# A change to a kernel

A Trainium2 kernel in Tile for eight cores. Each change is traced through the code before it is run; then its result is given, and at the end why.

## The inputs

From the reference program:

~~~python
D_MODEL = 1024
BATCH = 1
SEQ = 1024
DEPTH = 1
N_ATT_HEADS = 8
ATT_HEAD_DIM = 64
ATT_WIDTH = N_ATT_HEADS * ATT_HEAD_DIM
KV_LATENT = 128
IDX_HEADS = 4
IDX_DIM = 64
TOPK_MAX = 256
Q_BLOCK = 128
N_MLP_GROUPS = 8
MLP_GROUP_DIM = 64
MLP_WIDTH = N_MLP_GROUPS * MLP_GROUP_DIM
CHUNK = 128
MIX_WIDTH = ATT_WIDTH + MLP_WIDTH
D_FF = 2816
DEEPNORM_ALPHA = float((2 * DEPTH) ** 0.25)
DEEPNORM_BETA = float((8 * DEPTH) ** -0.25)
LN_EPS = 1e-5
IN_COLS = ATT_WIDTH + KV_LATENT + IDX_HEADS * IDX_DIM + IDX_DIM + IDX_HEADS + 2 * MLP_WIDTH
SPLITS = tuple(np.cumsum([ATT_WIDTH, KV_LATENT, IDX_HEADS * IDX_DIM, IDX_DIM, IDX_HEADS]).tolist())
kernel_name = "hybrid_dsa_gmlp_macaron_deepnorm"
_first_inputs = setup_float32
_narrow_inputs = setup_float32
~~~

The reference program's inputs, by name, type and shape, before any split over the cores:

~~~text
x: bfloat16 [1, 1024, 1024]
ffn1_w1: bfloat16 [1, 1024, 2816]
ffn1_w3: bfloat16 [1, 1024, 2816]
ffn1_w2: bfloat16 [1, 2816, 1024]
ln1_g: bfloat16 [1, 1024]
ln1_b: bfloat16 [1, 1024]
w_in: bfloat16 [1, 1024, 1988]
kv_norm_g: bfloat16 [1, 128]
w_uk: bfloat16 [1, 8, 128, 64]
w_uv: bfloat16 [1, 8, 128, 64]
gmlp_ln_g: bfloat16 [1, 512]
gmlp_ln_b: bfloat16 [1, 512]
gmlp_ws: bfloat16 [1, 8, 128, 128]
gmlp_bs: bfloat16 [1, 8, 128]
w_out: bfloat16 [1, 1024, 1024]
ln2_g: bfloat16 [1, 1024]
ln2_b: bfloat16 [1, 1024]
ffn2_w1: bfloat16 [1, 1024, 2816]
ffn2_w3: bfloat16 [1, 1024, 2816]
ffn2_w2: bfloat16 [1, 2816, 1024]
ln3_g: bfloat16 [1, 1024]
ln3_b: bfloat16 [1, 1024]
~~~

## The kernel

This version passes the check below.

~~~python
import numpy as np
from concourse import mybir
import concourse.bass as bass
from concourse.libnrt import PhysicalAddress, get_dma_mask_from_physical, logical_to_physical_core_id
F32 = mybir.dt.float32
F16 = mybir.dt.float16
BF = mybir.dt.bfloat16
A = mybir.AluOpType
AF = mybir.ActivationFunctionType
POOL = mybir.EngineType.Pool
GROUP = [list(range(8))]
ALPHA = 2.0 ** 0.25
EPS = 1e-5
NIT = 12
BIG = 16384.0
TIE = 2.0 ** -12
S1 = 16.0
S2 = 64.0
SM = 16.0 * ALPHA
def input_shard_spec():
    return {
        "x": (None, ("core_a", "core_b"), None),
        "ffn1_w1": (None, None, "hbm"),
        "ffn1_w3": (None, None, "hbm"),
        "ffn1_w2": (None, "hbm", None),
    }
def kernel(tc, ins, outs):
    nc = tc.nc
    V, S, G, PE, SP = nc.vector, nc.scalar, nc.gpsimd, nc.tensor, nc.sync
    x = ins["x"][0]
    from contextlib import ExitStack
    with ExitStack() as es:
        C = es.enter_context(tc.sbuf_pool(name="const", bufs=1))
        W = es.enter_context(tc.sbuf_pool(name="wts", bufs=11))
        B = es.enter_context(tc.sbuf_pool(name="work", bufs=1))
        R2 = es.enter_context(tc.sbuf_pool(name="rot", bufs=2))
        P1 = es.enter_context(tc.psum_pool(name="one", bufs=4))
        P2 = es.enter_context(tc.psum_pool(name="two", bufs=2))
        def one(dt=F32, shape=(128, 512)):
            return P1.tile(list(shape), dt, name="one", tag="one")
        def two():
            return P2.tile([128, 1024], F32, name="two", tag="two")
        def chunk():
            return W.tile([128, 4096], BF, name="wchunk", tag="wchunk")
        def after(inst, dep):
            tc.add_manual_dep(inst.ins, dep.ins.name, mybir.DependencyInfo(mybir.DependencyClass.Sync, mybir.DependencyReason.DATA),
                              reason="keep the exchange's DMA window clear")
        rbuf = [C.tile([128, 512], F32, name="rbuf%d" % i) for i in range(2)]
        ki_all = C.tile([128, 8, 128], F16, name="ki_all")
        c_all = C.tile([128, 8, 256], F16, name="c_all")
        OUT = ((0, 256), (256, 384), (640, 384))
        yP = [C.tile([128, 8, n], BF, name="yP%d" % a) for a, n in OUT]
        cc = es.enter_context(tc.collective(
            replica_groups=GROUP,
            shared_outs=[rbuf[0][:], rbuf[1][:], ki_all[:], c_all[:]] + [y[:] for y in yP], sems=7))
        es.enter_context(tc.manual_schedule())
        xin = B.tile([128, 2048], BF, name="xin", tag="u")
        for i in range(2):
            SP.dma_start(out=xin[:, i * 1024:(i + 1) * 1024], in_=x[i * 128:(i + 1) * 128, :])
        w1v = ins["ffn1_w1"][0].rearrange("(k p) f -> p k f", p=128)
        w3v = ins["ffn1_w3"][0].rearrange("(k p) f -> p k f", p=128)
        w2v = ins["ffn1_w2"][0].rearrange("(t p) d -> p t d", p=128)
        NF1 = 11
        w1c, w3c, w2c = [], [], []
        for c0 in range(0, NF1, 4):
            n = min(4, NF1 - c0)
            t1, t3 = chunk(), chunk()
            v1 = t1[:].rearrange("p (k f) -> p k f", k=8)
            v3 = t3[:].rearrange("p (k f) -> p k f", k=8)
            step = 2 if c0 == 0 else n
            for s in range(0, n, step):
                m = min(step, n - s)
                a, b = (c0 + s) * 128, (c0 + s + m) * 128
                SP.dma_start(out=v1[:, :, s * 128:(s + m) * 128], in_=w1v[:, :, a:b])
                SP.dma_start(out=v3[:, :, s * 128:(s + m) * 128], in_=w3v[:, :, a:b])
            w1c.append(v1)
            w3c.append(v3)
        lnb = {}
        for nm in ("ln1_b", "ln2_b"):
            lnb[nm] = C.tile([8, 128], BF, name="rows_" + nm)
            SP.dma_start(out=lnb[nm][:], in_=ins[nm][0].rearrange("(k p) -> k p", p=128))
        wuk_n = C.tile([128, 8, 64], BF, name="wuk_n")
        SP.dma_start(out=wuk_n[:], in_=ins["w_uk"][0].rearrange("h c d -> c h d"))
        ws_n = C.tile([128, 8, 128], BF, name="ws_n")
        SP.dma_start(out=ws_n[:], in_=ins["gmlp_ws"][0].rearrange("g t s -> t g s"))
        for c0 in range(0, NF1, 4):
            n = min(4, NF1 - c0)
            t = chunk()
            v = t[:].rearrange("p (t d) -> p t d", t=4)
            SP.dma_start(out=v[:, 0:n, :], in_=w2v[:, c0:c0 + n, :])
            w2c.append(v)
        def bc_tile(nm, n):
            t = C.tile([128, n], BF, name="bc_" + nm, tag="bc_" + nm.replace("ln3", "ln1"))
            i = SP.dma_start(out=t[:], in_=ins[nm].broadcast_to([128, n]))
            return t, i
        win = ins["w_in"][0].rearrange("(k p) f -> p k f", p=128)
        def load_win(a, b):
            t = chunk()
            v = t[:].rearrange("p (k f) -> p k f", k=8)
            return v, SP.dma_start(out=v[:, :, 0:b - a], in_=win[:, :, a:b])
        wI, _ = load_win(512, 964)
        kvg, _ = bc_tile("kv_norm_g", 128)
        ones_h = C.tile([128, 128], F16, name="ones_h")
        idh = C.tile([128, 128], F16, name="idh")
        idb = C.tile([128, 128], BF, name="idb")
        G.memset(ones_h[:], 1.0)
        G.affine_select(out=idh[:], in_=ones_h[:], pattern=[[-1, 128]], base=0, channel_multiplier=1,
                        compare_op=A.is_equal, fill=0.0)
        V.tensor_copy(idb[:], idh[:])
        gpid = G.partition_id()
        tab = nc.inline_tensor(np.arange(1024, dtype=np.float32).reshape(1024, 1), name="qpos_table")
        qpos = C.tile([128, 1], F32, name="qpos")
        G.dma_start(out=qpos[:], in_=tab[bass.ds(gpid * 128, 128), :])
        jj = B.tile([128, 1024], F32, name="jj", tag="t4a")
        G.iota(jj[:], pattern=[[1, 1024]], base=0, channel_multiplier=0, allow_small_or_imprecise_dtypes=True)
        bsel = C.tile([8, 512], BF, name="bsel")
        G.memset(bsel[:], 1.0)
        G.affine_select(out=bsel[:], in_=bsel[:], pattern=[[1, 512]], base=0, channel_multiplier=-64,
                        compare_op=A.is_ge, fill=0.0)
        G.affine_select(out=bsel[:], in_=bsel[:], pattern=[[-1, 512]], base=63, channel_multiplier=64,
                        compare_op=A.is_ge, fill=0.0)
        rsel = C.tile([8, 1024], BF, name="rsel")
        G.memset(rsel[:], 1.0)
        G.affine_select(out=rsel[:], in_=rsel[:], pattern=[[1, 1024]], base=0, channel_multiplier=-128,
                        compare_op=A.is_ge, fill=0.0)
        G.affine_select(out=rsel[:], in_=rsel[:], pattern=[[-1, 1024]], base=127, channel_multiplier=128,
                        compare_op=A.is_ge, fill=0.0)
        idr = C.tile([128, 128], F16, name="idr")
        V.tensor_scalar(out=idr[:], in0=idh[:], scalar1=ALPHA / SM, scalar2=None, op0=A.mult)
        mhalf = C.tile([128, 1], F32, name="mhalf")
        V.memset(mhalf[:], -0.5)
        dum = C.tile([128, 1], F32, name="dum")
        zb = C.tile([128, 512], BF, name="zb")
        V.memset(zb[:], 0.0)
        def warm(n, rhs=None):
            d = one()
            for _ in range(n):
                PE.matmul(d[:], lhsT=idb[:], rhs=zb[:] if rhs is None else rhs, start=True, stop=True)
        warm(4)
        S.activation(out=dum[:], in_=mhalf[:], func=AF.Silu)
        xT = yP[0][:].rearrange("p a b -> p (a b)").rearrange("p (a b) -> p a b", a=8)
        for i in range(2):
            for hf in range(2):
                pt = one(BF, (128, 1024))
                for j in range(4):
                    k = hf * 4 + j
                    PE.transpose(pt[:, j * 128:(j + 1) * 128], xin[:, i * 1024 + k * 128:i * 1024 + (k + 1) * 128], idb[:])
                src = pt[:, 0:512].rearrange("p (k t) -> p k t", k=4)
                dst = xT[:, hf * 4:hf * 4 + 4, i * 128:(i + 1) * 128]
                if hf == 0:
                    S.activation(out=dst, in_=src, func=AF.Copy)
                else:
                    V.tensor_copy(dst, src)
        cm = C.tile([128, 1024], F16, name="cm")
        def mask_tables():
            cmx = B.tile([128, 1024], F32, name="cmx", tag="t4b")
            V.tensor_scalar(out=cmx[:], in0=jj[:], scalar1=qpos[:], scalar2=-40000.0, op0=A.is_gt, op1=A.mult)
            V.scalar_tensor_tensor(out=cm[:], in0=jj[:], scalar=-TIE, in1=cmx[:], op0=A.mult, op1=A.add)
        ta = B.tile([128, NIT, 3], F32, name="ta")
        tb = B.tile([128, NIT + 1, 3], F32, name="tb")
        tw = B.tile([128, NIT, 2], F32, name="tw")
        z3 = B.tile([128, 3], F32, name="z3")
        zm = B.tile([128, 3], F32, name="zm")
        zw = B.tile([128, 3], F32, name="zw")
        V.memset(ta[:], 1e9)
        V.memset(z3[:], 1e9)
        LO, HI, ZW = -BIG - 64.0, BIG + 64.0, 1024 * TIE
        for j, v in enumerate((-ZW / 2 - LO / 2, HI / 2 + ZW / 2, LO / 2)):
            V.memset(zm[:, j:j + 1], v)
        for j, v in enumerate((ZW + LO, HI - ZW, -LO)):
            V.memset(zw[:, j:j + 1], v)
        for i in range(NIT):
            V.memset(tw[:, i, 0:1], 2.0 ** -(i + 1))
            V.memset(tw[:, i, 1:2], -2.0 ** -(i + 1) if i == NIT - 1 else -2.0 ** -(i + 2))
        vpar = V.partition_id() % 2
        hT = yP[2][:].bitcast(F16).rearrange("p a b -> p (a b)")[:, 0:NF1 * 256].rearrange("p (a b) -> p a b", a=NF1)
        for f0 in range(0, NF1, 2):
            n = min(2, NF1 - f0)
            pa, pb = one(), one()
            for wc, ps in ((w1c, pa), (w3c, pb)):
                for j in range(n):
                    f = f0 + j
                    for k in range(8):
                        PE.matmul(ps[:, j * 256:(j + 1) * 256],
                                  lhsT=wc[f // 4][:, k, (f % 4) * 128:(f % 4 + 1) * 128],
                                  rhs=xT[:, k, :], start=(k == 0), stop=(k == 7))
            sl = R2.tile([128, 512], F32, name="silu", tag="p")
            w = n * 256
            S.activation(out=sl[:, :w], in_=pa[:, :w], func=AF.Silu)
            pv3, sv3 = (t[:, :w].rearrange("p (f t) -> p f t", f=n) for t in (pb, sl))
            for i in range(2):
                slot = (vpar if i == 0 else 1 - vpar) * 128
                V.scalar_tensor_tensor(out=hT[:, f0:f0 + n, bass.ds(slot, 128)], in0=pv3[:, :, i * 128:(i + 1) * 128],
                                       scalar=1.0 / S1, in1=sv3[:, :, i * 128:(i + 1) * 128], op0=A.mult, op1=A.mult)
            if f0 == 6:
                mask_tables()
        wukT = C.tile([128, 4, 128], BF, name="wukT")
        pt = one(BF, (128, 1024))
        for j in range(4):
            PE.transpose(pt[:, j * 128:(j + 1) * 128], wuk_n[:, 2 * j:2 * j + 2, :].rearrange("p a d -> p (a d)"), idb[:])
        V.tensor_copy(wukT[:].rearrange("p a b -> p (a b)"), pt[:, 0:512])
        G.affine_select(out=ws_n[:], in_=ws_n[:], pattern=[[0, 8], [-1, 128]], base=0, channel_multiplier=1,
                        compare_op=A.is_ge, fill=0.0)
        wsT = C.tile([128, 8, 128], BF, name="wsT")
        pt = one(BF, (128, 1024))
        for j in range(8):
            PE.transpose(pt[:, j * 128:(j + 1) * 128], ws_n[:, j, :], idb[:])
        V.tensor_copy(wsT[:].rearrange("p a b -> p (a b)"), pt[:])
        PIECES = ((0, 512), (512, 320), (832, 192))
        def ffn_half(y, piece, hv, wcs, nf):
            a, n = piece
            for f in range(nf):
                PE.matmul(y[:, 0:n], lhsT=hv(f),
                          rhs=wcs[f // 4][:, f % 4, a:a + n],
                          start=(f == 0), stop=(f == nf - 1))
        wki2 = C.tile([128, 8, 128], BF, name="wki2")
        for i in range(2):
            V.tensor_copy(wki2[:, :, i * 64:(i + 1) * 64], wI[:, :, 384:448])
        ysend = [B.tile([128, 512], F32, name="ysend%d" % i, tag=("t4a", "sc")[i]) for i in range(2)]
        xr = B.tile([128, 1024], F32, name="xr", tag="t4b")
        for n in range(2):
            yo = one()
            ffn_half(yo, (n * 512, 512), lambda f: hT[:, f, 128:256], w2c, NF1)
            gate0 = S.activation(out=ysend[n][:], in_=yo[:], func=AF.Copy, scale=S1 / (2 * ALPHA))
            if n == 0:
                g1, d = bc_tile("ln1_g", 1024)
                after(d, gate0)
                b1, _ = bc_tile("ln1_b", 1024)
            for arm in tc.SwitchCoreId([POOL], n=128):
                pe = PhysicalAddress.from_phys(arm.pa.phys ^ 1)
                cc.remote_dma(rbuf[n][:], ysend[n][:], remote_sem=cc.sems[5 + n], pid=pe.pnc, routing_id=pe.rid,
                              dma_engine_mask=get_dma_mask_from_physical(arm.pa.phys, pe.phys))
            cc.wait_inc(cc.sems[5 + n], 16, acquire=[rbuf[n][:]])
            V.tensor_tensor(out=xr[:, n * 512:(n + 1) * 512], in0=xin[:, bass.ds(vpar * 1024 + n * 512, 512)],
                                    in1=rbuf[n][:], op=A.add)
        wQ, d = load_win(0, 512)
        after(d, gate0)
        wZ1, _ = load_win(1476, 1988)
        bs_n = C.tile([8, 128], BF, name="bs_n")
        SP.dma_start(out=bs_n[:], in_=ins["gmlp_bs"][0])
        def residual_stats(ps, scale, res, name, pieces):
            u = B.tile([128, 1024], F32, name="u", tag="u")
            st = B.tile([128, len(ps), 6], F32, name="st_" + name)
            for i, (a, n) in enumerate(pieces):
                sl = slice(a, a + n)
                V.scalar_tensor_tensor(out=u[:, sl], in0=ps[i][:, 0:n], scalar=scale, in1=res[:, sl], op0=A.mult, op1=A.add)
                V.bn_stats(out=st[:, i, :], in_=u[:, sl])
            return u, st
        def moments(st, eps, name):
            mv = B.tile([128, 2], F32, name="mv_" + name)
            V.bn_aggr(out=mv[:], in_=st[:].rearrange("p a b -> p (a b)"))
            ve = B.tile([128, 1], F32, name="ve_" + name)
            V.tensor_scalar(out=ve[:], in0=mv[:, 1:2], scalar1=eps, scalar2=None, op0=A.add)
            rs = B.tile([128, 1], F32, name="rs_" + name)
            G.tensor_tensor(out=rs[:], in0=ve[:], in1=mhalf[:], op=A.pow)
            return mv, rs
        def shifts(rows):
            pts = []
            for hf in range(2):
                pt = one()
                PE.matmul(pt[:], lhsT=rows[:], rhs=rsel[:, hf * 512:(hf + 1) * 512], start=True, stop=False)
                pts.append(pt)
            return pts
        def norm_T(halves, mv, rs, g, pts):
            vs, res = [], []
            for i in range(2):
                v = B.tile([128, 512], F16, name="xn%d" % i, tag="xn%d" % i)
                V.scalar_tensor_tensor(out=v[:], in0=halves[i], scalar=mv[:, 0:1], in1=g[:, i * 512:(i + 1) * 512],
                                       op0=A.subtract, op1=A.mult)
                vs.append(v)
            dgr = B.tile([128, 128], F16, name="dgr", tag="dgr")
            S.activation(out=dgr[:], in_=idh[:], func=AF.Copy, scale=rs[:])
            for hf in range(2):
                pt = pts[hf]
                xt = B.tile([128, 4, 128], F16, name="xnT%d" % hf, tag="xnT%d" % hf)
                for j in range(4):
                    PE.matmul(pt[:, j * 128:(j + 1) * 128], lhsT=vs[hf][:, j * 128:(j + 1) * 128], rhs=dgr[:],
                              start=False, stop=(j == 3))
                if hf == 0:
                    S.activation(out=xt[:].rearrange("p a b -> p (a b)"), in_=pt[:], func=AF.Copy)
                else:
                    V.tensor_copy(xt[:].rearrange("p a b -> p (a b)"), pt[:])
                res.append(xt)
            return vs, lambda k: res[k // 4][:, k % 4, :]
        yw = [one() for _ in PIECES]
        for n, pc in enumerate(PIECES):
            ffn_half(yw[n], pc, lambda f: hT[:, f, 0:128], w2c, NF1)
        pts = shifts(lnb["ln1_b"])
        warm(4)
        u1, st1 = residual_stats(yw, S1 / (2 * ALPHA), xr, "l1", PIECES)
        mv1, rs1 = moments(st1, EPS / ALPHA ** 2, "l1")
        xn1, x1T = norm_T([u1[:, 0:512], u1[:, 512:1024]], mv1, rs1, g1, pts)
        pk = one()
        for k in range(8):
            PE.matmul(pk[:, 0:128], lhsT=wki2[:, k, :], rhs=x1T(k), start=(k == 0), stop=(k == 7))
        kib = B.tile([128, 128], F16, name="kib")
        S.activation(out=kib[:], in_=pk[:, 0:128], func=AF.Copy)
        inc = cc.remote_dma_broadcast_einops(ki_all[:], kib[:], remote_sem=cc.sems[0], repeat="R p f -> S p R f")
        cc.wait_inc(cc.sems[0], inc, acquire=[ki_all[:]])
        pc = one()
        for k in range(8):
            PE.matmul(pc[:, 0:128], lhsT=x1T(k), rhs=wI[:, k, 0:128], start=(k == 0), stop=(k == 7))
        for k in range(8):
            PE.matmul(pc[:, 128:132], lhsT=x1T(k), rhs=wI[:, k, 448:452], start=(k == 0), stop=(k == 7))
        sq = B.tile([128, 128], F32, name="sq")
        ssq = B.tile([128, 1], F32, name="ssq")
        S.activation(out=sq[:], in_=pc[:, 0:128], func=AF.Square, accum_out=ssq[:])
        msq = B.tile([128, 1], F32, name="msq")
        V.tensor_scalar(out=msq[:], in0=ssq[:], scalar1=1.0 / 128, scalar2=EPS, op0=A.mult, op1=A.add)
        crs = B.tile([128, 1], F32, name="crs")
        G.tensor_tensor(out=crs[:], in0=msq[:], in1=mhalf[:], op=A.pow)
        wis = B.tile([128, 4], F32, name="wis")
        V.tensor_scalar(out=wis[:], in0=pc[:, 128:132], scalar1=0.5 / 8.0, scalar2=None, op0=A.mult)
        dg = B.tile([128, 4, 128], F16, name="dg")
        cb = B.tile([128, 256], F16, name="cb")
        V.scalar_tensor_tensor(out=cb[:, 0:128], in0=pc[:, 0:128], scalar=crs[:], in1=kvg[:], op0=A.mult, op1=A.mult)
        pq = one()
        for j in range(2):
            for k in range(8):
                PE.matmul(pq[:, j * 128:(j + 1) * 128], lhsT=wI[:, k, 128 + j * 128:256 + j * 128], rhs=x1T(k),
                          start=(k == 0), stop=(k == 7))
        acc2 = [two(), two()]
        acc = [t[:, 0:512] for t in acc2]
        def fill(n):
            for _ in range(n):
                PE.matmul(acc2[0][:, 512:1024], lhsT=idb[:], rhs=zb[:], start=True, stop=True)
        pqq = acc2[1][:, 512:1024]
        def q_part(js):
            for j in js:
                for k in range(8):
                    PE.matmul(pqq[:, j * 128:(j + 1) * 128], lhsT=wQ[:, k, j * 128:(j + 1) * 128], rhs=x1T(k),
                              start=(k == 0), stop=(k == 7))
        q_part((0,))
        pt = one(F16, (128, 1024))
        PE.transpose(pt[:, 0:128], cb[:, 0:128], idh[:])
        V.tensor_copy(cb[:, 128:256], pt[:, 0:128])
        inc = cc.remote_dma_broadcast_einops(c_all[:], cb[:], remote_sem=cc.sems[1], repeat="R p f -> S p R f")
        cc.wait_inc(cc.sems[1], inc, acquire=[c_all[:]])
        for h in range(4):
            gate3 = V.tensor_scalar(out=dg[:, h, :], in0=idh[:], scalar1=wis[:, h:h + 1], scalar2=None, op0=A.mult)
        wZ0, d = load_win(964, 1476)
        after(d, gate3)
        qiT = B.tile([128, 2, 128], F16, name="qiT")
        S.activation(out=qiT[:].rearrange("p a b -> p (a b)"), in_=pq[:, 0:256], func=AF.Copy)
        S.activation(out=dum[:], in_=mhalf[:], func=AF.Gelu_apprx_tanh)
        qT = B.tile([128, 4, 128], F16, name="qT")
        rl = [R2.tile([128, 1024], F16, name="rl%d" % h, tag=("p", "ms")[h % 2]) for h in range(4)]
        def logits(h, n):
            lo = 64 * (h % 2)
            lg = one()
            PE.matmul(lg[:], lhsT=qiT[lo:lo + 64, h // 2, :], rhs=ki_all[lo:lo + 64, 4 * n:4 * n + 4, :],
                      start=True, stop=True)
            if n == 0:
                S.activation(out=rl[h][:, 0:512], in_=lg[:], func=AF.Relu)
            else:
                V.tensor_scalar(out=rl[h][:, 512:1024], in0=lg[:], scalar1=0.0, scalar2=None, op0=A.max)
        def weigh(h):
            for n in (1, 0):
                i = PE.matmul(acc[n], lhsT=dg[:, h, :], rhs=rl[h][:, n * 512:(n + 1) * 512],
                              start=(h == 0), stop=(h == 3))
            return i
        fill(3)
        for h, n in ((0, 0), (1, 1), (0, 1), (1, 0)):
            logits(h, n)
        for n in range(2):
            logits(2, n)
        weigh(0)
        for n in (1, 0):
            logits(3, n)
        for h in range(1, 4):
            gate2 = weigh(h)
        glg, d = bc_tile("gmlp_ln_g", 512)
        after(d, gate2)
        glb, _ = bc_tile("gmlp_ln_b", 512)
        wuv = C.tile([128, 8, 64], BF, name="wuv")
        SP.dma_start(out=wuv[:], in_=ins["w_uv"][0].rearrange("h c d -> c h d"))
        wo_v = ins["w_out"][0].rearrange("(t p) d -> p t d", p=128)
        woc = []
        for i in range(2):
            t = chunk()
            v = t[:].rearrange("p (t d) -> p t d", t=4)
            SP.dma_start(out=v[:], in_=wo_v[:, 4 * i:4 * i + 4, :])
            woc.append(v)
        g2, _ = bc_tile("ln2_g", 1024)
        b2, _ = bc_tile("ln2_b", 1024)
        NF2 = 22
        w1v = ins["ffn2_w1"][0].rearrange("(k p) f -> p k f", p=128)
        w3v = ins["ffn2_w3"][0].rearrange("(k p) f -> p k f", p=128)
        w2v = ins["ffn2_w2"][0].rearrange("(t p) d -> p t d", p=128)
        f1c, f3c, f2c = [], [], []
        for c0 in range(0, NF2, 4):
            n = min(4, NF2 - c0)
            for wv, lst in ((w1v, f1c), (w3v, f3c)):
                t = chunk()
                v = t[:].rearrange("p (k f) -> p k f", k=8)
                SP.dma_start(out=v[:, :, 0:n * 128], in_=wv[:, :, c0 * 128:(c0 + n) * 128])
                lst.append(v)
        for c0 in range(0, NF2, 4):
            n = min(4, NF2 - c0)
            t = chunk()
            v = t[:].rearrange("p (t d) -> p t d", t=4)
            SP.dma_start(out=v[:, 0:n, :], in_=w2v[:, c0:c0 + n, :])
            f2c.append(v)
        g3, _ = bc_tile("ln3_g", 1024)
        b3, _ = bc_tile("ln3_b", 1024)
        ax1 = B.tile([128, 1024], F32, name="ax1", tag="t4b")
        ax16 = B.tile([128, 1024], F16, name="ax16", tag="u")
        def residual2():
            for i in range(2):
                sl = slice(i * 512, (i + 1) * 512)
                S.activation(out=ax1[:, sl], in_=xn1[i][:], func=AF.Copy, scale=rs1[:])
                G.tensor_tensor(out=ax1[:, sl], in0=ax1[:, sl], in1=b1[:, sl], op=A.add)
        am2 = B.tile([128, 2], F32, name="am2")
        for n in (1, 0):
            V.tensor_reduce(out=am2[:, n:n + 1], in_=acc[n], op=A.max, axis=mybir.AxisListType.X,
                            apply_absolute_value=True)
        amax = B.tile([128, 1], F32, name="amax")
        V.tensor_scalar(out=amax[:], in0=am2[:, 0:1], scalar1=am2[:, 1:2], scalar2=1.0 / BIG, op0=A.max, op1=A.mult)
        V.tensor_scalar(out=amax[:], in0=amax[:], scalar1=1e-30, scalar2=None, op0=A.max)
        ainv = B.tile([128, 1], F32, name="ainv")
        V.reciprocal(out=ainv[:], in_=amax[:])
        sn = B.tile([128, 1024], F16, name="sn")
        sn1 = B.tile([128, 512], F16, name="sn1", tag="vl")
        V.scalar_tensor_tensor(out=sn[:, 0:512], in0=acc[0], scalar=ainv[:], in1=cm[:, 0:512], op0=A.mult, op1=A.add)
        S.activation(out=sn1[:], in_=acc[1], func=AF.Copy, scale=ainv[:])
        V.tensor_tensor(out=sn[:, 512:1024], in0=sn1[:], in1=cm[:, 512:1024], op=A.add)
        ug = B.tile([128, 512], F16, name="ug")
        vg = B.tile([128, 512], F32, name="vg", tag="vg")
        vn = B.tile([128, 512], F32, name="vn", tag="vn")
        vl = B.tile([128, 512], F16, name="vl", tag="vl")
        gsum = B.tile([128, 1], F32, name="gsum")
        gssq = B.tile([128, 1], F32, name="gssq")
        gnm = B.tile([128, 1], F32, name="gnm")
        gve = B.tile([128, 1], F32, name="gve")
        grs = B.tile([128, 1], F32, name="grs")
        def gate_part(dst, wz):
            pz = one()
            for k in range(8):
                PE.matmul(pz[:], lhsT=x1T(k), rhs=wz[:, k, :], start=(k == 0), stop=(k == 7))
            if dst is vg:
                S.activation(out=vg[:], in_=pz[:], func=AF.Gelu_apprx_tanh, accum_out=gsum[:])
                G.tensor_scalar(out=gnm[:], in0=gsum[:], scalar1=-1.0 / 512, scalar2=None, op0=A.mult)
                S.activation(out=vn[:], in_=vg[:], func=AF.Square, bias=gnm[:], accum_out=gssq[:])
                G.tensor_scalar(out=gve[:], in0=gssq[:], scalar1=1.0 / 512, scalar2=EPS, op0=A.mult, op1=A.add)
                G.tensor_tensor(out=grs[:], in0=gve[:], in1=mhalf[:], op=A.pow)
                G.tensor_tensor(out=gnm[:], in0=gnm[:], in1=grs[:], op=A.mult)
            else:
                S.activation(out=ug[:], in_=pz[:], func=AF.Gelu_apprx_tanh)
        gate_part(vg, wZ1)
        q_part((1, 2, 3))
        S.activation(out=qT[:].rearrange("p a b -> p (a b)"), in_=pqq, func=AF.Copy)
        pab = two()
        for h in range(8):
            lo = 64 * (h % 2)
            a = lo * 8 + (h // 2) * 128
            PE.matmul(pab[:, a:a + 128], lhsT=wukT[lo:lo + 64, h // 2, :], rhs=qT[lo:lo + 64, h // 2, :],
                      start=True, stop=True)
        S.activation(out=vn[:], in_=vg[:], func=AF.Identity, scale=grs[:], bias=gnm[:])
        G.tensor_tensor(out=vn[:], in0=vn[:], in1=glg[:], op=A.mult)
        G.tensor_tensor(out=vl[:], in0=vn[:], in1=glb[:], op=A.add)
        gate_part(ug, wZ0)
        qab = B.tile([128, 8, 128], F16, name="qab")
        S.activation(out=qab[:].rearrange("p (i r) b -> p r i b", r=2), in_=pab[:].rearrange("p (r i b) -> p r i b", r=2, i=4),
                     func=AF.Copy, scale=0.125)
        S.activation(out=dum[:], in_=mhalf[:], func=AF.Exp)
        scrs = [B.tile([128, 1024], F16, name="scr%d" % i, tag=t) for i, t in ((0, "sc"), (1, "t4a"))]
        scr = scrs[0]
        scr3 = B.tile([128, 3], F32, name="scr3")
        V.tensor_scalar(out=scr[:], in0=sn[:], scalar1=-ZW + TIE / 2, scalar2=0.0, op0=A.is_ge, op1=A.add, accum_out=z3[:, 0:1])
        V.tensor_scalar(out=scrs[1][:], in0=sn[:], scalar1=TIE / 2, scalar2=0.0, op0=A.is_ge, op1=A.add, accum_out=z3[:, 1:2])
        wid = B.tile([128, 1], F32, name="wid")
        scr3b = B.tile([128, 3], F32, name="scr3b")
        V.scalar_tensor_tensor(out=scr3[:], in0=z3[:], scalar=255.5, in1=zm[:], op0=A.is_ge, op1=A.mult,
                               accum_out=tb[:, 0, 1:2])
        V.scalar_tensor_tensor(out=scr3b[:], in0=z3[:], scalar=255.5, in1=zw[:], op0=A.is_ge, op1=A.mult, accum_out=wid[:])
        def probe(i):
            scr = scrs[i % 2]
            V.tensor_scalar(out=scr[:], in0=sn[:], scalar1=tb[:, i, 1:2], scalar2=0.0, op0=A.is_ge, op1=A.add,
                            accum_out=ta[:, i, 0:1])
            if i == 0:
                V.tensor_scalar(out=tb[:, 0:NIT, 0:3:2], in0=tw[:], scalar1=wid[:], scalar2=None, op0=A.mult)
            return V.scalar_tensor_tensor(out=scr3[:], in0=ta[:, i, :], scalar=255.5, in1=tb[:, i, :], op0=A.is_ge, op1=A.mult,
                                          accum_out=tb[:, i + 1, 1:2])
        def paced(dep, n):
            d = one()
            for j in range(n):
                i = PE.matmul(d[:], lhsT=idb[:], rhs=zb[:], start=True, stop=True)
                if j == 0:
                    after(i, dep)
        mb = B.tile([128, 1024], BF, name="mb")
        gmT = B.tile([128, 4, 128], F16, name="gmT")
        def gm_trans():
            pt = one(F16, (128, 1024))
            for j in range(4):
                PE.transpose(pt[:, j * 128:(j + 1) * 128], gm[:, j * 128:(j + 1) * 128], idh[:])
            S.activation(out=gmT[:].rearrange("p a b -> p (a b)"), in_=pt[:, 0:512], func=AF.Copy)
        rsum = B.tile([128, 8], F32, name="rsum")
        rinv = B.tile([128, 8], F32, name="rinv")
        nmx = B.tile([128, 8], F32, name="nmx")
        ss, mss, ps, pTs, pos = ({} for _ in range(5))
        def scores(h):
            s = two()
            for n in range(2):
                PE.matmul(s[:, n * 512:(n + 1) * 512], lhsT=qab[:, h, :], rhs=c_all[:, 4 * n:4 * n + 4, 128:256],
                          start=True, stop=True)
            ss[h] = s
        def maxes(h):
            rowmax(h)
            expo(h)
        def rowmax(h):
            ms = R2.tile([128, 1024], F32, name="ms", tag="ms")
            V.tensor_tensor_reduce(out=ms[:], in0=ss[h][:], in1=mb[:], op0=A.add, op1=A.min, scale=-1.0, scalar=3e38,
                                   accum_out=nmx[:, h:h + 1])
            mss[h] = ms
        def expo(h):
            p = R2.tile([128, 1024], F16, name="p", tag="p")
            S.activation(out=p[:], in_=mss[h][:], func=AF.Exp, scale=-1.0, bias=nmx[:, h:h + 1], accum_out=rsum[:, h:h + 1])
            ps[h] = p
        def part(k):
            return (0, k) if k < 3 else (1, k - 3)
        def trans(h):
            if h == 6:
                pts = [P2.tile([128, 2048], F16, name="two", tag="two") for _ in range(2)]
            else:
                pts = [one(F16, (128, 1024)), one(F16, (128, 1024))]
            for k in range(8):
                t, j = part(k)
                PE.transpose(pts[t][:, j * 128:(j + 1) * 128], ps[h][:, k * 128:(k + 1) * 128], idh[:])
            b = R2.tile([128, 640], F16, name="pTb", tag="pTb")
            a = R2.tile([128, 384], F16, name="pTa", tag="pTa")
            pTs[h] = (a, b, pts)
            trans_out(h)
        def trans_out(h):
            a, b, pts = pTs[h]
            if h == 6:
                V.tensor_copy(a[:], pts[0][:, 0:384])
            else:
                S.activation(out=a[:], in_=pts[0][:, 0:384], func=AF.Copy)
            V.tensor_copy(b[:], pts[1][:, 0:640])
        def values(h):
            if h in (0, 4, 7):
                pos[h] = (one(), h)
            else:
                pos[h] = pos[h - 1]
            po, h0 = pos[h]
            for k in range(8):
                t, j = part(k)
                PE.matmul(po[:, (h - h0) * 128:(h - h0 + 1) * 128], lhsT=c_all[:, k, 0:128],
                          rhs=pTs[h][t][:, j * 128:(j + 1) * 128], start=(k == 0), stop=(k == 7))
        oT = B.tile([128, 8, 128], F16, name="oT")
        att = B.tile([128, 512], F16, name="att")
        attT = {}
        def latent(h0, h1):
            po = pos[h0][0]
            dst, src = oT[:, h0:h1, :].rearrange("p a b -> p (a b)"), po[:, 0:(h1 - h0) * 128]
            if h0 == 4:
                V.tensor_scalar(out=dst, in0=src, scalar1=1.0 / 64, scalar2=None, op0=A.mult)
            else:
                S.activation(out=dst, in_=src, func=AF.Copy, scale=1.0 / 64)
        def uv(pa, h0, h1):
            for h in range(h0, h1):
                PE.matmul(pa[:, (h % 4) * 64:(h % 4 + 1) * 64], lhsT=oT[:, h, :], rhs=wuv[:, h, :], start=True, stop=True)
        def norm(pa, h0, h1):
            n = h1 - h0
            c0 = h0 % 4 * 64
            V.tensor_tensor(out=att[:, h0 * 64:h1 * 64].rearrange("p (h d) -> p h d", h=n),
                            in0=pa[:, c0:c0 + n * 64].rearrange("p (h d) -> p h d", h=n),
                            in1=rinv[:, h0:h1].unsqueeze(2).broadcast_to([128, n, 64]), op=A.mult)
        def recip(h0, h1):
            hs = slice(h0, h1)
            V.tensor_scalar(out=rinv[:, hs], in0=rsum[:, hs], scalar1=SM / 64, scalar2=None, op0=A.mult)
            V.reciprocal(out=rinv[:, hs], in_=rinv[:, hs])
        def turn(j0, j1, on_dve=False):
            pt = one(F16, (128, 1024))
            t = B.tile([128, (j1 - j0) * 128], F16, name="attT%d" % j0)
            for j in range(j0, j1):
                PE.transpose(pt[:, (j - j0) * 128:(j - j0 + 1) * 128], att[:, j * 128:(j + 1) * 128], idh[:])
                attT[j] = t[:, (j - j0) * 128:(j - j0 + 1) * 128]
            if on_dve:
                V.tensor_copy(t[:], pt[:, 0:(j1 - j0) * 128])
            else:
                S.activation(out=t[:], in_=pt[:, 0:(j1 - j0) * 128], func=AF.Copy)
        for i in range(NIT):
            dep = probe(i)
            if i < NIT - 1:
                paced(dep, 2)
            if i == 2:
                pv = one()
                PE.matmul(pv[:], lhsT=bs_n[:], rhs=bsel[:], start=True, stop=False)
                for g in range(8):
                    PE.matmul(pv[:, g * 64:(g + 1) * 64], lhsT=wsT[:, g, :], rhs=vl[:, g * 64:(g + 1) * 64], start=False, stop=(g == 7))
                svs = B.tile([128, 512], F32, name="svs", tag="vg")
                S.activation(out=svs[:], in_=pv[:], func=AF.Copy, scale=1.0 / SM)
                gm = B.tile([128, 512], F16, name="gm", tag="vl")
                G.tensor_tensor(out=gm[:], in0=svs[:], in1=ug[:], op=A.mult)
                residual2()
            if i == 4:
                scores(0)
                scores(1)
            if i == 5:
                gm_trans()
            if i == 7:
                for n in range(2):
                    sl = slice(n * 512, (n + 1) * 512)
                    y = one()
                    for j in range(4):
                        PE.matmul(y[:], lhsT=gmT[:, j, :], rhs=woc[1][:, j, sl], start=(j == 0), stop=(j == 3))
                    gr = B.tile([128, 512], F32, name="gr%d" % n, tag=("vn", "vg")[n])
                    S.activation(out=gr[:], in_=y[:], func=AF.Copy, scale=SM / ALPHA)
                    G.tensor_tensor(out=ax16[:, sl], in0=ax1[:, sl], in1=gr[:], op=A.add)
        V.tensor_scalar(out=mb[:], in0=sn[:], scalar1=tb[:, NIT, 1:2], scalar2=-1e30, op0=A.is_lt, op1=A.mult)
        maxes(0)
        maxes(1)
        HALVES = ((0, 512), (512, 512))
        def out_proj(j):
            for i, (a, n) in enumerate(HALVES):
                PE.matmul(ym[i], lhsT=attT[j], rhs=woc[0][:, j, a:a + n], start=False, stop=False)
        for h in range(7):
            if h + 2 < 8:
                scores(h + 2)
                rowmax(h + 2)
            trans(h)
            if h + 2 < 8:
                expo(h + 2)
            if h > 0:
                values(h - 1)
        latent(0, 4)
        values(6)
        ym = [two()[:, 0:512] for _ in HALVES]
        latent(4, 7)
        recip(0, 7)
        trans(7)
        pa = one()
        uv(pa, 0, 4)
        norm(pa, 0, 4)
        pa = one()
        uv(pa, 4, 7)
        norm(pa, 4, 7)
        values(7)
        recip(7, 8)
        PE.matmul(ym[0], lhsT=idr[:], rhs=ax16[:, 0:512], start=True, stop=False)
        latent(7, 8)
        turn(0, 3)
        pb = one()
        uv(pb, 7, 8)
        norm(pb, 7, 8)
        PE.matmul(ym[1], lhsT=idr[:], rhs=ax16[:, 512:1024], start=True, stop=False)
        out_proj(0)
        turn(3, 4)
        out_proj(1)
        S.activation(out=dum[:], in_=mhalf[:], func=AF.Silu)
        for i, (a, n) in enumerate(HALVES):
            for j in (2, 3):
                PE.matmul(ym[i], lhsT=attT[j], rhs=woc[0][:, j, a:a + n], start=False, stop=(j == 3))
        pts = shifts(lnb["ln2_b"])
        warm(5)
        st2 = B.tile([128, 2, 6], F32, name="st_l2")
        for i in range(2):
            V.bn_stats(out=st2[:, i, :], in_=ym[i])
        mv2, rs2 = moments(st2, EPS / SM ** 2, "l2")
        xn2, x2T = norm_T(ym, mv2, rs2, g2, pts)
        ax2 = B.tile([128, 1024], F32, name="ax2", tag="t4a")
        for i in range(2):
            sl = slice(i * 512, (i + 1) * 512)
            S.activation(out=ax2[:, sl], in_=xn2[i][:], func=AF.Copy, scale=rs2[:])
            G.tensor_tensor(out=ax2[:, sl], in0=ax2[:, sl], in1=b2[:, sl], op=A.add)
        h2 = B.tile([128, NF2, 128], F16, name="h2", tag="hT")
        for f0 in range(0, NF2, 4):
            n = min(4, NF2 - f0)
            pa, pb = one(), one()
            for wc, pp in ((f1c, pa), (f3c, pb)):
                for j in range(n):
                    f = f0 + j
                    for k in range(8):
                        PE.matmul(pp[:, j * 128:(j + 1) * 128], lhsT=wc[f // 4][:, k, (f % 4) * 128:(f % 4 + 1) * 128],
                                  rhs=x2T(k), start=(k == 0), stop=(k == 7))
            sl = R2.tile([128, 512], F32, name="silu", tag="p")
            w = n * 128
            S.activation(out=sl[:, :w], in_=pa[:, :w], func=AF.Silu)
            V.scalar_tensor_tensor(out=h2[:, f0:f0 + n, :].rearrange("p f t -> p (f t)"), in0=pb[:, :w],
                                   scalar=1.0 / S2, in1=sl[:, :w], op0=A.mult, op1=A.mult)
        pid = nc.partition_id()
        PIECES = ((0, 512), (512, 384), (896, 128))
        y2 = [one() for _ in PIECES]
        for n, pc in enumerate(PIECES):
            ffn_half(y2[n], pc, lambda f: h2[:, f, :], f2c, NF2)
        u3, st3 = residual_stats(y2, S2 / (2 * ALPHA), ax2, "l3", PIECES)
        mv3, rs3 = moments(st3, EPS / ALPHA ** 2, "l3")
        vo = [B.tile([128, n], F16, name="vo%d" % i, tag=("xn0", "xn1", "vl")[i]) for i, (a, n) in enumerate(OUT)]
        yo16 = [B.tile([128, n], BF, name="yo16_%d" % i) for i, (a, n) in enumerate(OUT)]
        def centered(i):
            a, n = OUT[i]
            V.scalar_tensor_tensor(out=vo[i][:], in0=u3[:, a:a + n], scalar=mv3[:, 0:1], in1=g3[:, a:a + n],
                                   op0=A.subtract, op1=A.mult)
        def scaled(i):
            S.activation(out=vs3[i][:], in_=vo[i][:], func=AF.Copy, scale=rs3[:])
        vs3 = [B.tile([128, n], F16, name="vs3_%d" % i, tag=("xnT0", "xnT1", "mb")[i]) for i, (a, n) in enumerate(OUT)]
        for i in range(2):
            centered(i)
        for i in range(3):
            if i < 2:
                scaled(i)
        for i, ((a, n), dst) in enumerate(zip(OUT, yP)):
            if i == 1:
                centered(2)
                scaled(2)
            V.tensor_tensor(out=yo16[i][:], in0=vs3[i][:], in1=b3[:, a:a + n], op=A.add)
            for arm in tc.SwitchCoreId([POOL], n=256):
                base, me = arm.logical - arm.logical % 8, arm.logical % 8
                dp = logical_to_physical_core_id(base, arm.node_id_4)
                pe = PhysicalAddress.from_phys(dp)
                if me != 0:
                    cc.remote_dma(dst[:, me, :], yo16[i][:], remote_sem=cc.sems[2 + i], pid=pe.pnc, routing_id=pe.rid,
                                  dma_engine_mask=get_dma_mask_from_physical(arm.pa.phys, dp))
                else:
                    tot = sum(bin(get_dma_mask_from_physical(logical_to_physical_core_id(base + s, arm.node_id_4), dp)).count("1")
                              for s in range(1, 8))
                    cc.wait_inc(cc.sems[2 + i], tot, acquire=[dst[:]])
        ov = outs[0][0].rearrange("(r p) d -> p r d", p=128)
        with tc.If(pid == 0):
            for (a, n), y in zip(OUT, yo16):
                SP.dma_start(out=ov[:, 0, a:a + n], in_=y[:])
            for (a, n), dst in zip(OUT, yP):
                SP.dma_start(out=ov[:, 1:8, a:a + n], in_=dst[:, 1:8, :])
~~~

## The check

Each version is built for the chip and then run in the instruction-level simulator with its race detector on. The run must end, and the outputs must be finite and agree with the reference within bounds. A version can fail by a data race, a semaphore race, a deadlock, NaN or inf, wrong values, a read of memory that it has not written, or a refusal by the build. The simulator fills memory that was never written with NaN and refuses most reads of bytes that still belong to an earlier tile. Tile gives a tile its slot at its first write; tiles of one tag take their slots in the order in which the code first writes them, while other ready work may be reordered; a deadlock over slots is found when the kernel is built.

## Change 1, to the kernel above

~~~diff
--- before.py
+++ after.py
@@ -256,9 +256,9 @@
             return mv, rs
         def shifts(rows):
             pts = []
-            for hf in range(2):
+            for q in range(4):
                 pt = one()
-                PE.matmul(pt[:], lhsT=rows[:], rhs=rsel[:, hf * 512:(hf + 1) * 512], start=True, stop=False)
+                PE.matmul(pt[:, 0:256], lhsT=rows[:], rhs=rsel[:, q * 256:(q + 1) * 256], start=True, stop=False)
                 pts.append(pt)
             return pts
         def norm_T(halves, mv, rs, g, pts):
@@ -270,18 +270,19 @@
                 vs.append(v)
             dgr = B.tile([128, 128], F16, name="dgr", tag="dgr")
             S.activation(out=dgr[:], in_=idh[:], func=AF.Copy, scale=rs[:])
-            for hf in range(2):
-                pt = pts[hf]
-                xt = B.tile([128, 4, 128], F16, name="xnT%d" % hf, tag="xnT%d" % hf)
-                for j in range(4):
-                    PE.matmul(pt[:, j * 128:(j + 1) * 128], lhsT=vs[hf][:, j * 128:(j + 1) * 128], rhs=dgr[:],
-                              start=False, stop=(j == 3))
-                if hf == 0:
-                    S.activation(out=xt[:].rearrange("p a b -> p (a b)"), in_=pt[:], func=AF.Copy)
+            for q in range(4):
+                xt = B.tile([128, 2, 128], F16, name="xnT%d" % q, tag="xnT%d" % q)
+                for j in range(2):
+                    a = (q % 2) * 256 + j * 128
+                    PE.matmul(pts[q][:, j * 128:(j + 1) * 128], lhsT=vs[q // 2][:, a:a + 128], rhs=dgr[:],
+                              start=False, stop=(j == 1))
+                dst = xt[:].rearrange("p a b -> p (a b)")
+                if q % 2 == 0:
+                    S.activation(out=dst, in_=pts[q][:, 0:256], func=AF.Copy)
                 else:
-                    V.tensor_copy(xt[:].rearrange("p a b -> p (a b)"), pt[:])
+                    V.tensor_copy(dst, pts[q][:, 0:256])
                 res.append(xt)
-            return vs, lambda k: res[k // 4][:, k % 4, :]
+            return vs, lambda k: res[k // 2][:, k % 2, :]
         yw = [one() for _ in PIECES]
         for n, pc in enumerate(PIECES):
             ffn_half(yw[n], pc, lambda f: hT[:, f, 0:128], w2c, NF1)
@@ -345,25 +346,25 @@
         S.activation(out=dum[:], in_=mhalf[:], func=AF.Gelu_apprx_tanh)
         qT = B.tile([128, 4, 128], F16, name="qT")
         rl = [R2.tile([128, 1024], F16, name="rl%d" % h, tag=("p", "ms")[h % 2]) for h in range(4)]
-        def logits(h, n):
+        def logits(h, n, lg=None):
             lo = 64 * (h % 2)
-            lg = one()
-            PE.matmul(lg[:], lhsT=qiT[lo:lo + 64, h // 2, :], rhs=ki_all[lo:lo + 64, 4 * n:4 * n + 4, :],
+            lg = one()[:] if lg is None else lg
+            PE.matmul(lg, lhsT=qiT[lo:lo + 64, h // 2, :], rhs=ki_all[lo:lo + 64, 4 * n:4 * n + 4, :],
                       start=True, stop=True)
             if n == 0:
-                S.activation(out=rl[h][:, 0:512], in_=lg[:], func=AF.Relu)
+                S.activation(out=rl[h][:, 0:512], in_=lg, func=AF.Relu)
             else:
-                V.tensor_scalar(out=rl[h][:, 512:1024], in0=lg[:], scalar1=0.0, scalar2=None, op0=A.max)
+                V.tensor_scalar(out=rl[h][:, 512:1024], in0=lg, scalar1=0.0, scalar2=None, op0=A.max)
         def weigh(h):
             for n in (1, 0):
                 i = PE.matmul(acc[n], lhsT=dg[:, h, :], rhs=rl[h][:, n * 512:(n + 1) * 512],
                               start=(h == 0), stop=(h == 3))
             return i
         fill(3)
-        for h, n in ((0, 0), (1, 1), (0, 1), (1, 0)):
+        for h, n in ((0, 0), (0, 1), (1, 0), (1, 1)):
             logits(h, n)
-        for n in range(2):
-            logits(2, n)
+        logits(2, 0, acc2[0][:, 512:1024])
+        logits(2, 1)
         weigh(0)
         for n in (1, 0):
             logits(3, n)
@@ -628,25 +629,25 @@
         values(6)
         ym = [two()[:, 0:512] for _ in HALVES]
         latent(4, 7)
+        trans(7)
         recip(0, 7)
-        trans(7)
         pa = one()
         uv(pa, 0, 4)
         norm(pa, 0, 4)
         pa = one()
         uv(pa, 4, 7)
         norm(pa, 4, 7)
+        recip(7, 8)
+        for i, (a, n) in enumerate(HALVES):
+            PE.matmul(ym[i], lhsT=idr[:], rhs=ax16[:, a:a + n], start=True, stop=False)
         values(7)
-        recip(7, 8)
-        PE.matmul(ym[0], lhsT=idr[:], rhs=ax16[:, 0:512], start=True, stop=False)
         latent(7, 8)
-        turn(0, 3)
+        turn(0, 2)
         pb = one()
         uv(pb, 7, 8)
         norm(pb, 7, 8)
-        PE.matmul(ym[1], lhsT=idr[:], rhs=ax16[:, 512:1024], start=True, stop=False)
         out_proj(0)
-        turn(3, 4)
+        turn(2, 4)
         out_proj(1)
         S.activation(out=dum[:], in_=mhalf[:], func=AF.Silu)
         for i, (a, n) in enumerate(HALVES):
@@ -694,7 +695,7 @@
                                    op0=A.subtract, op1=A.mult)
         def scaled(i):
             S.activation(out=vs3[i][:], in_=vo[i][:], func=AF.Copy, scale=rs3[:])
-        vs3 = [B.tile([128, n], F16, name="vs3_%d" % i, tag=("xnT0", "xnT1", "mb")[i]) for i, (a, n) in enumerate(OUT)]
+        vs3 = [B.tile([128, n], F16, name="vs3_%d" % i, tag=("vn", "mb", "qab")[i]) for i, (a, n) in enumerate(OUT)]
         for i in range(2):
             centered(i)
         for i in range(3):
~~~

### Trace

1. The hunks in order.
   - `shifts`: the loop goes from two full 512-column tiles to four, each written in columns 0:256 (tag "one", PSUM). `rsel` is sliced by 256.
   - `norm_T`: four quarters, with SBUF tags xnT0 to xnT3, two blocks each. The returned index becomes `res[k // 2][:, k % 2, :]`.
   - `logits`: optional PSUM destination. Head order changes, and `logits(2, 0)` goes into `acc2[0][:, 512:1024]`.
   - Tail of attention: `trans(7)` precedes `recip(0, 7)`, `recip(7, 8)` and both `idr` matmuls precede `values(7)`, and the turns are split 2+2.
   - `vs3` tags become "vn", "mb", "qab".

2. Quarter indexing. For q=0, `rsel[:, 0:256]` selects bias rows 0 and 1, and j=0,1 take `vs[0]` columns 0 and 128, so k=0,1. For q=2, `rsel[:, 512:768]` selects rows 4,5, with `vs[1]` columns 0 and 128, so k=4,5. For q=3, columns 256 and 384 of `vs[1]` give k=6,7. The reader `res[k // 2][:, k % 2, :]` at k=5 gives res[2], block 1, which matches. `pts[q][:, 0:256]` is fully written by the bias matmul and accumulated by two matmuls of 128 columns. The values are right if the instructions run.

3. Accumulation bits. Each quarter is a separate `one()` tile of 128 x 512 F32, which is 2048 bytes, one bank. The Trainium skill's PSUM page says a first matmul clears the has_written bits of its whole bank in the quadrants written. Four quarters in four banks cannot clear each other's bits, so the shift survives until `start=False` adds to it.

4. Slots of "one" at the first norm. `P1` has `bufs=4`. `yw` takes three tiles, first written by `ffn_half`. The call `pts = shifts(lnb["ln1_b"])` then takes four more.
   - q=0 gets the fourth slot, once `yo` of n=1 has been read by the `ysend` copy.
   - q=1 needs a slot of `yw`. `yw[0]` is last read by `residual_stats` on the Vector engine, which depends on `xr` and on no later PE work, so it frees.
   - q=2 and q=3 get the slots of `yw[1]` and `yw[2]` the same way, after pieces 1 and 2 have been read.

   So shifts alone can finish, with the PE queue waiting on the Vector reads. At that point all four slots hold pts[0..3].

5. The next instruction in the code is `warm(4)`, with `d = one()` first written by `PE.matmul(d[:], ...)`. Which of the four slots can it take? A slot of pts[q] frees only after `S.activation(out=dst, in_=pts[q][:, 0:256])` or the `V.tensor_copy`. Those read what the `start=False` matmuls in `norm_T` write, and those matmuls stand after `warm(4)` in the PE stream. In PE order: shift 0, 1, 2, 3, warm (waits for a release of some pts), norm matmul q=0 (the only thing that leads to a release). The warm matmul waits for an instruction behind it on its own queue.

   Before the change, shifts held two slots, so `d` took a third, freed by a `residual_stats` read. The third and fourth pts tiles are what close the cycle.

6. Could the norm matmuls move ahead of warm? They are not first writes of a "one" tile, so the rule on first-write order does not itself forbid it. However, the kernel enters `es.enter_context(tc.manual_schedule())` before any of this work. The name, and filler such as `fill(3)` and `warm(4)` placed by hand, point to written order per engine. The body of `manual_schedule` is not printed. If order is kept, the build finds the cycle; if ready work may pass the blocked warm, q=0 would be evacuated first and `d` would then get its slot. The hand-ordered reading is the stronger one. The Trainium skill says matmuls start and complete in program order on TensorE, so the chip itself will not reorder them.

7. Second norm. `pts = shifts(lnb["ln2_b"])` is followed by `warm(5)`: again four live pts and a fifth "one" tile ahead of the norm matmuls. It is the same cycle, met later.

8. Logits. `acc2[0][:, 512:1024]` is the second bank of that `two()` tile, 512 F32 wide, and was written before only by `fill`. `logits(2, 0, ...)` uses `start=True` over the entire bank, and the Relu reads it on ScalarE. `weigh` targets `acc[0]`, which is the other bank, so no group's bits are disturbed. `lg` is now an access pattern in both branches, and uses as `lg` are consistent. The rl tags: rl[2] shares "p" with rl[0] over two buffers, rl[3] shares "ms" with rl[1], so no eviction is needed. The new order (0,0),(0,1),(1,0),(1,1) covers the same four products.

9. Attention tail. `expo(7)` ran at loop h=5, so `rsum[:, 7:8]` exists before `recip(7, 8)`. `trans(7)` takes two "one" tiles after `latent(0, 4)` and `latent(4, 7)` have been issued, so pos slots come free. Its pTa/pTb slots return after `values(5)`, issued at h=6. `ym` is two "two" slots released by the h=6 `trans_out`. Both `idr` matmuls open ym with `start=True` before any `out_proj`, and `ax16` was complete from probe 7.

10. Turns. `turn(0, 2)` reads att columns 0:256, heads 0 to 3, written by `norm(pa, 0, 4)`. `turn(2, 4)` reads columns 256:512, whose last head comes from `norm(pb, 7, 8)`, issued earlier. `out_proj(0)` and `out_proj(1)` use attT[0] and attT[1] from the first turn, and j=2,3 follow the second.

11. `vs3` tags. Sizes are 512, 768 and 768 bytes. "vn" holds 2048 (last tile gr0, read by the ax16 add), "mb" holds 2048 (last read by `rowmax(7)`), and qab holds 2048 (last read by `scores(7)`). All end long before `scaled`. The xnT total stays at 2 KiB, and attT stays at 1 KiB. No space fault.

12. Weighing. Values, indices, banks and space close. What remains is the slot cycle of steps 5 and 7: four shift tiles fill all four "one" slots and `warm` asks for a fifth before the matmuls that would release one. It arises on every schedule that keeps PE's written order, and the first norm meets it first. The forecast is a deadlock found when the kernel is built; the doubt is only whether the scheduler may let norm matmuls pass the blocked warm.

Verdict before the run: it deadlocks (chance of passing: 17 in 100).

### Result

The version deadlocked.

~~~text
concourse.bass_interp.DeadlockException: Deadlock detected!
Tile one_839 (needed by I-840, InstMatmult from kernel.py::138) is waiting for a slot of tag 'one' (without tag= or offset=, a tile's tag is its name) of pool 'one' (bufs=4); all of that tag's slots are held by one_831, one_833, one_835, one_837.
If the tiles on a line above must be live at the same time, raise bufs= for their tag or give some of them another tag.
Core 0, ins I-841, InstMatmult from kernel.py::138 deadlocked waiting for instruction I-840, InstMatmult from kernel.py::138 to start in instruction I-841
Core 0, ins I-842, InstMatmult from kernel.py::138 deadlocked waiting for instruction I-841, InstMatmult from kernel.py::138 to start in instruction I-842
Core 0, ins I-865, InstMatmult from kernel.py::277 deadlocked waiting for instruction I-843, InstMatmult from kernel.py::138 to start in instruction I-865
Core 0, ins I-866, InstMatmult from kernel.py::277 deadlocked waiting for instruction I-865, InstMatmult from kernel.py::277 to start in instruction I-866
Core 0, ins I-867, InstActivation from kernel.py::281 deadlocked waiting for instruction I-866, InstMatmult from kernel.py::277 to complete in instruction I-867
Core 0, ins I-867, InstActivation from kernel.py::281 deadlocked waiting for instruction I-865, InstMatmult from kernel.py::277 to complete in instruction I-867
Core 0, ins I-869, InstMatmult from kernel.py::277 deadlocked waiting for instruction I-866, InstMatmult from kernel.py::277 to start in instruction I-869
Core 0, ins I-871, InstTensorCopy from kernel.py::283 deadlocked waiting for instruction I-869, InstMatmult from concourse/ker
~~~

## Trying a fix

Step 5 found it: one_839 is the `d` of `warm(4)`, whose four matmuls start at I-840; one_831 to one_837 are the four shift tiles, and I-865, the first norm matmul, queues behind I-843. Step 7 names the twin at `warm(5)`. Warming must precede `shifts` at both places.

~~~diff
--- before.py
+++ after.py
@@ -287,6 +287,6 @@
         for n, pc in enumerate(PIECES):
             ffn_half(yw[n], pc, lambda f: hT[:, f, 0:128], w2c, NF1)
+        warm(4)
         pts = shifts(lnb["ln1_b"])
-        warm(4)
         u1, st1 = residual_stats(yw, S1 / (2 * ALPHA), xr, "l1", PIECES)
         mv1, rs1 = moments(st1, EPS / ALPHA ** 2, "l1")
@@ -654,6 +654,6 @@
             for j in (2, 3):
                 PE.matmul(ym[i], lhsT=attT[j], rhs=woc[0][:, j, a:a + n], start=False, stop=(j == 3))
+        warm(5)
         pts = shifts(lnb["ln2_b"])
-        warm(5)
         st2 = B.tile([128, 2, 6], F32, name="st_l2")
         for i in range(2):
~~~

At the first norm `d` takes the fourth slot beside `yw`; the four shift tiles then need only the finished `d` and the three `yw` reads, none behind a later PE instruction. At the second, older tiles are already drained by copies. `pk` waits only for an evacuation behind issued norm matmuls. Four quarters stay in four banks and no space is added. The remaining risk is a hidden fault in the reordered attention tail or the new `vs3` tags. Chance of passing: 88 in 100.

The patched version passed the check.

The run confirms that the build orders both norms and the check passes; the patched version was not run on a chip. The patch cures the fault and keeps the four quarters, but the filler no longer stands between the shifts and the norm matmuls. The `warm(5)` hunk was not tested alone. Of the older tiles at the second norm, `pb` is drained by the multiply in `norm`, not by a copy. "Warming must precede `shifts`" is too strong: a filler tile of tag "two" takes no slot of "one". The code shows no third place.

## Why change 1 failed

The rule comes from the message: tag 'one' has `bufs=4`, and a fifth tile waits until a live one is released. Where the queue keeps written order, as it did here under `manual_schedule`, and every release needs an instruction behind the waiting one on the same queue, no release ever comes. Before the change `shifts` held two slots, so the filler's `d` could take one that a `residual_stats` read had freed, and that read waited for no later PE instruction.

On a chip. The build stops while the instructions are being ordered, so no program exists and nothing reaches a chip.

The trace in hindsight. The forecast was right. Steps 4 and 5 decided it, and step 5's cycle is the one the message shows. Recounted: one bank of 2048 bytes per tile, xnT 4 x 512 bytes, attT 512 + 512, `vs3` 512, 768 and 768 bytes; all hold.

Step 6 rested on the unprinted body of `manual_schedule` and left open that norm matmuls might pass the blocked warm. The message settles it: written order on the queue was kept. Step 7's second cycle was not reached in the failing run; the patched version does not have it, since `warm(5)` is moved too. The passing run supports steps 8 to 11 as far as the check goes.

To carry over. When a change splits a PSUM tile into more tiles of one tag that live across other code, count the tiles live at each later first write of that tag, filler such as `warm` included, against `bufs`. Then ask whether every release needs an instruction that stands behind the waiting one on the same queue.
